# A change to a kernel

A Trainium2 kernel in raw Bass. Each change is traced through the code before it is run; then its result is given, and at the end why.

## The inputs

From the reference program:

~~~python
D_MODEL = 1024
BATCH = 1
SEQ = 256
DEPTH = 2
HEAD_DIM = 64
N_HEADS = 4
BRANCH_WIDTH = N_HEADS * HEAD_DIM
N_BRANCHES = 4
Q_BLOCK = 128
RMS_EPS = 1e-6
DSW_PATTERNS = ((128, 1), (512, 4), (2048, 16))
MLA_Q_RANK = 192
MLA_KV_RANK = 128
MLA_NOPE_DIM = 64
MLA_ROPE_DIM = 32
MLA_V_DIM = 64
ROPE_THETA = 10000.0
NSA_CMP_BLOCK = 32
NSA_CMP_STRIDE = 16
NSA_CMP_HIDDEN = 128
NSA_SEL_BLOCK = 64
NSA_TOP_N = 16
NSA_WINDOW = 512
NSA_KV_DIM = 64
NSA_FORCE_SCORE = 1e9
N_ALIBI_HEADS = 8
D_IN = sum(w for _, w in IN_SPLITS)
N_MIXERS = 2
N_ATTN_LAYERS = (DEPTH + 1) // 2
N_RWKV_LAYERS = DEPTH // 2
DA_HEADS = 8
DA_HEAD_DIM = D_MODEL // (2 * DA_HEADS)
DA_QBLOCK = 128
RMS_EPS_2 = 1e-5
RW_HEAD = 64
RW_HEADS = D_MODEL // RW_HEAD
RW_DECAY_LORA = max(32, int(round(1.8 * D_MODEL ** 0.5 / 32)) * 32)
RW_AAA_LORA = max(32, int(round(1.8 * D_MODEL ** 0.5 / 32)) * 32)
RW_MV_LORA = max(32, int(round(1.3 * D_MODEL ** 0.5 / 32)) * 32)
RW_GN_EPS = 64e-5
MOE_GROUPS = 4
def setup_inputs(seed=0):
    out = dict(first_inputs(seed))
    for name, value in second_inputs(seed + 1).items():
        if name != "x":
            out[name + "_2"] = value
    return out
def setup_inputs(seed=0):
    import zlib
    import numpy as np
    out = dict(_drawn_inputs(seed))
    spreads = {}
    factors = {'mla_q_norm': 7.563,
     'mla_kv_norm': 4.418,
     'nsa_b1': 8.0,
     'nsa_b2': 6.786,
     'b_merge': 8.0,
     'attn_subln_g_2': 6.259,
     'rw_w1_2': 8.0,
     'rw_w2_2': 8.0,
     'rw_a0_2': 5.66,
     'rw_k_k_2': 8.0,
     'rw_k_a_2': 7.034,
     'rw_lnx_g_2': 22.492,
     'rw_lnx_b_2': 24.318,
     'moe_rg_b_2': 8.0,
     'moe_re_b_2': 8.0}
    for name, (base, spread) in spreads.items():
        noise = np.random.default_rng([zlib.crc32(name.encode()), seed]).standard_normal(out[name].shape)
        drawn = base * np.exp(spread * noise) if base else spread * noise
        out[name] = __import__('jax').numpy.asarray(drawn.astype(out[name].dtype))
    for name, factor in factors.items():
        out[name] = (out[name] * factor).astype(out[name].dtype)
    return out
~~~

## The kernel

This version passes the check below. Parts that the changes do not touch are left out, as marked.

~~~python
import math
from contextlib import ExitStack
import numpy as np
import concourse.bass as bass
from concourse import mybir
F = mybir.dt.float32
ALU = mybir.AluOpType
ACT = mybir.ActivationFunctionType
AX = mybir.AxisListType.X
ADD, SUB, MUL, MAX, MIN = ALU.add, ALU.subtract, ALU.mult, ALU.max, ALU.min
P = 128
S = 256
D = 1024
NT = 2
KT = 8
L1 = 2
RING = 4
MORE = 4
# ... lines 19 to 21 left out
E = 32
ALPHA = 4.0 ** 0.25
HORD = (0, 2, 1, 3)
def tables():
# ... lines 26 to 36 left out
        for tt in range(NT):
# ... lines 38 to 40 left out
    per_tile("bc", np.stack([np.where(dist >= 0, -sl_c[h] * dist, NEG) for h in HORD]))
# ... lines 42 to 47 left out
    for tt in range(NT):
# ... lines 49 to 52 left out
    inv = 10000.0 ** (-np.arange(16) / 16.0)
# ... lines 54 to 82 left out
class Done:
    def __init__(self, sem):
        self.sem, self.n, self.at, self.known = sem, 0, {}, False
    def one(self, name=None):
        self.n += 1
        if name is not None:
            self.name(name)
        return self.sem, 1
    def to(self, count, name=None):
# ... lines 92 to 96 left out
    def name(self, name):
        assert not self.known or self.at[name] == self.n, (name, self.at[name], self.n)
        self.at[name] = self.n
    def __call__(self, name):
        return self.sem, self.at[name] if self.known else 1
    def all(self):
        return self.sem, self.n
# ... lines 104 to 120 left out
        self.next, self.free, self.held = 0, [()] * len(self.tiles), set()
# ... lines 122 to 127 left out
        old, self.free[i] = self.free[i], free
# ... lines 129 to 136 left out
        k, _, count = self.at.get(name, (0, None, 16))
# ... lines 138 to 142 left out
def bc(ap, shape):
    return ap.to_broadcast(shape)
def flat(a):
    return a.rearrange("p k s -> p (k s)")
def two(p, w):
# ... lines 148 to 157 stand in the diff
    return ap[:, 0:kt * w].rearrange("p (k n) -> p k n", k=kt)
def memory(nc, T, out, ctx):
    m = Memory()
    tabs = tables()
    def sb(name, w, parts=P):
# ... lines 163 to 166 left out
    m.dve, m.act, m.pool, m.pe = Done(sem("dve_done")), Done(sem("act_done")), Done(sem("pool_done")), Done(sem("pe_done"))
    m.engines = (m.dve, m.act, m.pool, m.pe)
    m.ps = Slots([ctx.enter_context(nc.psum_tensor(f"ps{i}", [P, 1024], F))[:, :] for i in range(4)])
    m.ring = [sb(f"ring{i}", SLOT) for i in range(RING)]
# ... lines 171 to 175 left out
    m.hb = sb("hb", 2 * D).rearrange("p (t d) -> p t d", t=NT)
    m.hT = sb("hT", 2 * D).rearrange("p (k s) -> p k s", k=KT)
    m.mT = sb("mT", 2 * D).rearrange("p (k s) -> p k s", k=KT)
# ... lines 179 to 181 left out
    def carve(w):
        a = arena[:, at[0]:at[0] + w]
        at[0] += w
        assert at[0] <= 21900, at[0]
        return a
    tab = m.tab = {}
# ... lines 188 to 191 left out
        tab[k] = m.tcom[:, o:o + tabs[k].shape[1]]
# ... lines 193 to 195 left out
    m.idn = tab["idn"]
# ... lines 197 to 199 left out
    m.lnr = sb("lnr", 2 * D).rearrange("p (a d) -> p a d", a=2)
# ... lines 201 to 215 left out
        tab[k] = carve(tabs[k].shape[1])
# ... lines 217 to 225 left out
    f.qT, f.kT = (carve(512).rearrange("p (j s) -> p j s", j=2) for _ in range(2))
# ... lines 227 to 233 left out
    f.rT = carve(256)
# ... lines 235 to 248 left out
    d.qT, d.kT = (carve(2048).rearrange("p (h s) -> p h s", h=8) for _ in range(2))
# ... lines 250 to 276 left out
    e.lo = carve(72).rearrange("p (t n) -> p t n", t=NT)
# ... lines 278 to 283 left out
    def big():
        return carve(2048).rearrange("p (k s) -> p k s", k=KT)
    r.rT, r.kT, r.kk, r.aT, r.Lc = (big() for _ in range(5))
    r.vt, r.gt = (carve(2048).rearrange("p (t n) -> p t n", t=NT) for _ in range(2))
    r.bon = carve(32).rearrange("p (t h) -> p t h", t=NT)
    r.pc = carve(32).rearrange("p (k c) -> p k c", k=KT)
    r.st = carve(512).rearrange("p (k n) -> p k n", k=KT)
    mark = at[0]
    r.xx, r.xa, r.lw = (big() for _ in range(3))
    r.xb, r.xc = m.mT, m.hb.rearrange("p t d -> p (t d)").rearrange("p (k s) -> p k s", k=KT)
# ... lines 294 to 303 stand in the diff
    tab, idn, hT, x = m.tab, m.idn, m.hT, m.x
    ps = m.ps
    ps.restart()
    def mm(lst, name=None):
        for n, (o, l, r, first, last) in enumerate(lst):
            i = t.matmul(o, l, r, start=first, stop=last, skip_group_check=True)
            if n == len(lst) - 1:
                i.then_inc(*pe.one(name))
    def mm_to(lst, count, name):
        for n, (o, l, r, first, last) in enumerate(lst):
            i = t.matmul(o, l, r, start=first, stop=last, skip_group_check=True)
            if n == len(lst) - 1:
                i.then_inc(*pe.to(count, name))
    def tr(lst, name=None):
        for n, (o, a, e) in enumerate(lst):
            i = t.transpose(o, a, e)
            if n == len(lst) - 1:
                i.then_inc(*pe.one(name))
    def tile(name, *free):
        p, old = ps.take(name, *free)
        for engine, done in old:
            t.wait_ge(*engine(done))
        return p
# ... lines 327 to 355 left out
    def first_layer(l):
        f, L = m.first, f"l{l} "
        qT, kT, v, gates = f.qT, f.kT, f.v, []
# ... lines 359 to 382 left out
        def score_qk(q, k):
            def go(p, i):
                SL = P * (i + 1)
# ... lines 386 to 430 left out
        for h in range(4):
            j, hh = h // 2, h % 2
# ... lines 433 to 435 left out
        for h in range(4):
            j, hh = h // 2, h % 2
# ... lines 438 to 442 left out
        for i in range(NT):
            tk = slice(i * P, (i + 1) * P)
# ... lines 445 to 456 left out
        def score_b(p, i):
            SL, tk, lst = P * (i + 1), slice(i * P, (i + 1) * P), []
# ... lines 459 to 498 left out
        for i in (1, 0):
            tk = slice(i * P, (i + 1) * P)
# ... lines 501 to 530 left out
        p2 = tile(L + "d sum1", (dve, L + "d s1"))
# ... lines 532 to 582 left out
        for i, _ in parts:
# ... lines 584 to 591 left out
    def diff_attention():
# ... lines 593 to 613 left out
        def back(g, i):
            n = f"da{g}{i} "
            a = (d.Sb, d.S2)[g % 2][i][:, 0:2 * P * (i + 1)]
            p = tile(n + "tr", (act, n + "pt"))
# ... lines 618 to 650 left out
    def moe(l):
        e, M = m.moe, f"moe{l} "
# ... lines 653 to 679 left out
        for half in range(2):
            gather(psum[0][:, 512 * half:512 * half + 512], half, M + f"first gather{half}")
        gates_T(psum[1][:, 0:512], M + "first gatesT")
        for pr in range(E // 2):
# ... lines 684 to 761 left out
            with t.Else():
# ... lines 763 to 787 left out
                t.wait_ge(*act(N1 + "all in"))
# ... lines 789 to 797 left out
        ps.free = [((dve, M + "experts"), (act, M + "experts"))] * 4
        pe.name(M + "end")
        t.wait_ge(*dve(M + "end"))
# ... lines 801 to 807 stand in the diff
                for k in range(4 * half, 4 * half + 4) for i in range(NT)], n)
        def proj(name, ready, src):
# ... lines 810 to 816 left out
        lv = wcols(m.w("rw lora1"), KT, 288)
# ... lines 818 to 856 left out
        p = tile("rw bon", (dve, "rw bon"))
# ... lines 858 to 963 stand in the diff
                p = tile(name, (act, name + " out a"), (dve, name + " out b"))
                t.wait_ge(*dve(f"rw o{i} normed"))
                tr([(p[:, k * P:(k + 1) * P], m.hb[:, i, k * P:(k + 1) * P], idn) for k in range(KT)], name)
# ... lines 967 to 974 left out
    diff_attention()
# ... lines 976 to 1000 stand in the diff
    def after_own():
        if dve.n:
            v.wait_ge(*dve.all())
    def tt(o, a, b, op, name=None):
        after_own()
        v.tensor_tensor(o, a, b, op).then_inc(*dve.one(name))
    def ts(o, a, s1, s2, op0, op1, name=None):
        after_own()
        if op1 is None:
            v.tensor_scalar(o, a, s1, None, op0).then_inc(*dve.one(name))
        else:
            v.tensor_scalar(o, a, s1, s2, op0, op1).then_inc(*dve.one(name))
    def stt(o, a, s, b, op0, op1, name=None):
        after_own()
        v.scalar_tensor_tensor(out=o, in0=a, scalar=s, in1=b, op0=op0, op1=op1).then_inc(*dve.one(name))
    def red(o, a, op, name=None):
        after_own()
        v.tensor_reduce(o, a, AX, op).then_inc(*dve.one(name))
# ... lines 1019 to 1021 left out
    def cp(o, a, name=None):
        after_own()
        v.tensor_copy(o, a).then_inc(*dve.one(name))
    def ms(o, val, name=None):
        after_own()
        v.memset(o, val).then_inc(*dve.one(name))
# ... lines 1028 to 1040 left out
    def scores(n, T, p, Sb, SL, scale, bias, guard):
        s_ = Sb[:, 0:4 * SL]
# ... lines 1043 to 1066 left out
    def first_layer(l):
# ... lines 1068 to 1082 left out
        def y4(i):
# ... lines 1084 to 1178 left out
        o4 = f.ob.rearrange("p t (h n) -> p (t h) n", h=4)
# ... lines 1180 to 1271 left out
        for _, part in parts:
            part()
        for i, _ in parts:
# ... lines 1275 to 1284 left out
    def diff_attention():
# ... lines 1286 to 1300 left out
        def back(g, i):
# ... lines 1302 to 1331 left out
    def route(l):
        e, M = m.moe, f"moe{l} "
        lo, ex, eq, o1, ix = e.lo, e.ex, e.eq, e.k1, e.ix
# ... lines 1335 to 1375 left out
    def moe(l):
        e, M = m.moe, f"moe{l} "
# ... lines 1378 to 1423 left out
        for pr in range(E // 2):
# ... lines 1425 to 1429 left out
            with v.If(many != 0):
# ... lines 1431 to 1450 left out
                with v.Else():
# ... lines 1452 to 1469 left out
                    v.tensor_tensor(acc[:, 1, :], acc[:, 1, :], pt, ADD).then_inc(*dve.to(before + 20, N1 + "all in"))
            with v.Else():
# ... lines 1472 to 1481 left out
                v.tensor_tensor(acc[:, 1, :], acc[:, 1, :], psum[0], ADD).then_inc(*dve.to(before + 20, N1 + "all in"))
        dve.name(M + "experts")
        layer_norm(M, lambda i: acc[:, i, :], 2 if l == 0 else 5, (0, 1), lambda i: M + f"ln{i}")
        dve.name(M + "end")
        v.wait_ge(*pe(M + "end"))
        v.wait_ge(*act(M + "end"))
# ... lines 1488 to 1494 stand in the diff
        ts(xx[:, :, 0:1], hT[:, :, 0:1], -1.0, None, MUL, None)
        tt(xx[:, :, 1:S], hT[:, :, 0:S - 1], hT[:, :, 1:S], SUB)
        def mix(i, dst):
# ... lines 1498 to 1504 left out
        g_, v_ = flat(r.gt), flat(r.vt)
        ka3 = v_.rearrange("p (k s) -> p k s", k=KT)
        v.wait_ge(*act("rw kk"))
# ... lines 1508 to 1517 left out
        for k in range(KT):
            after_own()
            v.tensor_tensor_scan(Lc[:, k, :], tab["rst"], lw[:, k, :], 0.0, MUL, ADD).then_inc(*dve.one())
# ... lines 1521 to 1527 left out
        for n0 in range(0, 4, 2):
            v.wait_ge(*pe(f"rw kk{n0}"))
# ... lines 1530 to 1536 left out
        cp(r.pc, ka3.rearrange("p k (c s) -> p k c s", c=4)[:, :, :, 63], "rw pc")
        tt(flat(aT), flat(aT), flat(kk), MUL)
        v.wait_ge(*act("rw e3"))
# ... lines 1540 to 1623 stand in the diff
            def spread():
                ts(va, va, 1.0 / 64, 64e-5, MUL, ADD, n + " ms")
                v.wait_ge(*act(n + " rms"))
                rec(va, va)
# ... lines 1628 to 1630 left out
            return [lambda: red(mu, h16, ADD), lambda: ts(mu, mu, 1.0 / 64, None, MUL, None), lambda: tt(h16, h16, wide(mu), SUB),
                    lambda: tt(sq, y, y, MUL), lambda: red(va, s16, ADD), spread, lambda: tt(h16, h16, wide(va), MUL), times_g,
                    lambda: tt(y, y, m.lnr[:, 1, :], ADD, f"rw rows{i}"),
# ... lines 1634 to 1668 stand in the diff
            return go
        out_proj("rw", 4, [(i, part(i)) for i in range(NT)])
# ... lines 1671 to 1680 left out
def scalar_program(s, m):
    pe, act, dve = m.pe, m.act, m.dve
    T, tab, x, ps, sml, vcol = m.T, m.tab, m.x, m.ps, m.sml, m.vcol
    def after_own():
        if act.n:
            s.wait_ge(*act.all())
# ... lines 1687 to 1694 left out
    def cp(o, a, name=None):
        after_own()
        s.activation(o, a, ACT.Copy).then_inc(*act.one(name))
# ... lines 1698 to 1833 left out
        for _, part in parts:
            part()
        for i, _ in parts:
# ... lines 1837 to 1841 left out
    def diff_attention():
# ... lines 1843 to 1858 left out
        def back(g, i):
            n = f"da{g}{i} "
            s.wait_ge(*pe(n + "tr"))
            cp(d.PTb[i][:, 0:2 * P * (i + 1)], ps(n + "tr")[:, 0:2 * P * (i + 1)], n + "pt")
# ... lines 1863 to 1884 left out
    def moe(l):
        e, M = m.moe, f"moe{l} "
# ... lines 1887 to 1951 left out
        act.name(M + "end")
        s.wait_ge(*pe(M + "end"))
# ... lines 1954 to 1960 stand in the diff
            for half in range(2):
# ... lines 1962 to 1972 left out
        for n_, dst, bias in (("lw", r.lw, "w0"), ("aT", r.aT, "a0")):
# ... lines 1974 to 1996 left out
        s.wait_ge(*dve("rw pc"))
        for half in range(2):
# ... lines 1999 to 2074 stand in the diff
    s.dma_start(x, T["x"].rearrange("b (t p) d -> p (b t) d", p=P)).then_inc(m.x_landed, 16)
    s.dma_start(m.tcom, T["tcom"]).then_inc(m.consts_landed, 16)
# ... lines 2077 to 2090 left out
def gpsimd_program(g, m):
    pe, act, dve, pool = m.pe, m.act, m.dve, m.pool
    def rows(i):
# ... lines 2094 to 2096 left out
    for l in range(L1):
# ... lines 2098 to 2101 left out
        g.memset(m.first.blk.rearrange("p q a n -> p (q a n)"), 0.0).then_inc(*pool.one(L + "blk zero"))
# ... lines 2103 to 2106 left out
    for l in range(2):
        M = f"moe{l} "
        n = "da" if l == 0 else "rw"
        g.wait_ge(*pe(n + " end"))
        g.wait_ge(*act(n + " end"))
        g.wait_ge(*dve(n + " end"))
        g.memset(m.moe.acc, 0.0).then_inc(*pool.one(M + "acc zero"))
# ... lines 2114 to 2126 stand in the diff
    T, pe, act, dve = m.T, m.pe, m.act, m.dve
    ring, count, free = list(m.ring) + m.moe.lent, [0] * (RING + MORE), [None] * (RING + MORE)
    order = list(range(RING))
    def slot(name, freed):
# ... lines 2131 to 2135 left out
        free[k] = ((pe, freed),)
# ... lines 2137 to 2139 left out
    def cols(name, ap, c0, w, freed, kt=KT):
        k = slot(name, freed)
        count[k] += 1
        y.dma_start(ring[k][:, 0:kt * w], ap[:, kt * c0:kt * (c0 + w)]).then_inc(m.w.sems[k], 16)
# ... lines 2144 to 2146 left out
        for dst, src in parts:
# ... lines 2148 to 2152 left out
        for dst, src in ((m.row, T["rows"]), (m.tfirst, T["tfirst"]), (m.tab["cz0"], T["cz0"]), (m.tab["cz1"], T["cz1"])):
# ... lines 2154 to 2164 left out
        m.n_first = n
# ... lines 2166 to 2198 left out
        for half in range(2):
# ... lines 2200 to 2203 left out
    for half in range(2):
        cols(f"da wo{half}", T["attn_w_o_2"][0], 512 * half, 512, "da out0")
    def experts(l, was):
        M = f"moe{l} "
# ... lines 2208 to 2219 left out
    for half in range(2):
# ... lines 2221 to 2223 left out
           (lambda s: s[0:32, 2048:3072], T["rw_g2_2"][0, 128:160]))
    for half in range(2):
# ... lines 2226 to 2245 stand in the diff
                one(Tally(), m)
                for done in m.engines:
# ... lines 2248 to 2268 left out
_ROWS = (("subln", 128), ("lam", 256), ("mb", 72), ("nb2v", 128))
# ... lines 2270 to 2291 left out
def layout(i):
# ... lines 2293 to 2308 left out
    rows = np.tile(np.concatenate([r[n] for n, _ in _ROWS])[None], (P, 1))
# ... lines 2310 to 2344 left out
~~~

## The check

Each version is built for the chip and then run in the instruction-level simulator with its race detector on. The run must end, and the outputs must be finite and agree with the reference within bounds. A version can fail by a data race, a semaphore race, a deadlock, NaN or inf, wrong values, a read of memory that it has not written, or a refusal by the build. The simulator fills memory that was never written with NaN and refuses most reads of bytes that still belong to an earlier tile. The race detector takes semaphore waits and drains, with what follows from them, as order. Queue order serves between TensorE's matmuls and transposes, except in the row-tile case below; on another engine it does not order a compute instruction's write after an earlier compute instruction's read, whatever the distance. It also counts as data races, when nothing orders them, two engines on one PSUM bank and 32-partition quadrant, reads included; two matmuls from different row tiles of one tiling mode into one bank and quadrant; and two Pool instructions in which different Q7 cores both read or both write the same 16 partitions, the cores being counted from each operand's start partition. A wait on an engine's compute instruction covers its earlier compute instructions. Most reads of SBUF or PSUM bytes last written under another tensor's name are refused, padding included.

## Change 1, to the kernel above

~~~diff
--- before.py
+++ after.py
@@ -148,10 +148,8 @@
     return p.rearrange("p (a n) -> p a n", a=2)[:, :, 0:w]
 def u3(a):
     return a.rearrange("p (u n) -> p u n", n=64)
-def half_of(a, c):
-    return a.rearrange("p (u c n) -> p c u n", c=2, n=64)[64 * c:64 * c + 64, c]
-def rows_of(a, c):
-    return u3(a)[64 * c:64 * c + 64]
+def at_(u):
+    return u % 2 * 8 + u // 2
 def blk_of(a, c, u):
     return a[64 * c:64 * c + 64, u * 64:(u + 1) * 64]
 def wcols(ap, kt, w):
@@ -294,10 +292,9 @@
     r.loT, r.om = carve(256), carve(8)
     r.bT, r.aa = r.aT, r.kk
     at[0] = mark
-    own = carve(5120)
-    r.ones = [own[:, 1024 * i:1024 * i + 1024] for i in range(5)] + [m.lnr[:, 0, :]]
-    r.stb = carve(1024)
+    r.own = [carve(1024) for _ in range(6)]
     r.mu, r.va = ([carve(16) for _ in range(2)] for _ in range(2))
+    r.S = [None, r.st.rearrange("p k n -> p (k n)"), tab["cz1"][:, 0:512], tab["cz1"][:, 512:1024]]
     return m
 def tensor_program(t, m):
     pe, act, dve, pool = m.pe, m.act, m.dve, m.pool
@@ -801,7 +798,7 @@
         t.wait_ge(*act(M + "end"))
     def rwkv():
         r = m.rw
-        B, bd = blocks(m)
+        B = blocks(m)
         for half, n in enumerate(("rw in0", "rw in1")):
             p = tile(n, (dve if half else act, n + " out"))
             tr([(p[:, (k % 4) * 256 + i * P:(k % 4) * 256 + i * P + P], x[:, i, k * P:(k + 1) * P], idn)
@@ -858,106 +855,146 @@
         t.wait_ge(*dve("rw rk"))
         mm([(p[:, i * 512 + 2 * k:i * 512 + 2 * k + 2], r.xa[:, k, i * P:(i + 1) * P], tab["hnd"], True, True)
             for i in range(NT) for k in range(KT)], "rw bon")
-        for half in range(2):
+        def values(half):
             n = f"rw v{half}"
             p = tile(n, (act, n))
             o3 = p.rearrange("p (t n) -> p t n", t=NT)
             t.wait_ge(*m.w.landed(n))
             t.wait_ge(*dve("rw mix2"))
             mm(proj_tok(r.xc, wcols(m.w(n), KT, 512), KT, [o3[:, i, :] for i in range(NT)], slice(0, 512)), n)
-        pe.name("rw mid")
-        t.wait_ge(*dve("rw mid"))
-        t.wait_ge(*act("rw mid"))
-        t.wait_ge(*pool("rw zero"))
-        def pair(n, lhs, rhs, i):
-            p = tile(n, (dve, n))
-            r4 = rhs.rearrange("p (k c n) -> p k c n", k=KT, c=2)
-            mm([(p[64 * c:64 * c + 64, k * P:(k + 1) * P], lhs[:, k, i * P + 64 * c:i * P + 64 * c + 64], r4[:, k, c, :], True, True)
-                for k in range(KT) for c in range(2)], n)
-        for i in range(NT):
-            pl = PLACE[i]
-            t.wait_ge(*act(f"rw{i} spread a"))
-            pair(f"rw{i} N", r.bT, bd[pl["a"]], i)
-            pair(f"rw{i} ak", r.kT, bd[pl["a"]], i)
-            t.wait_ge(*act(f"rw{i} spread b"))
-            pair(f"rw{i} D", r.aa, bd[pl["b"]], i)
-            t.wait_ge(*dve(f"rw{i} spread r"))
-            pair(f"rw{i} rb", r.bT, bd[pl["r"]], i)
-            pair(f"rw{i} rk", r.kT, bd[pl["r"]], i)
-        def prod(n, lhs, rhs, g, *free):
-            p = tile(n, *free)
-            r4 = rhs.rearrange("p (m u n) -> p u m n", m=2, n=64)
-            o4 = p.rearrange("p (u m n) -> p u m n", m=2, n=64)
-            mm([(o4[:, u - 8 * g], lhs[:, u * P:(u + 1) * P], r4[:, u], True, True) for u in range(8 * g, 8 * g + 8)], n)
-        for step in range(4):
-            for i in range(NT):
-                d = B[i]
-                t.wait_ge(*act(f"rw{i} inv{step} bd"))
-                t.wait_ge(*dve(f"rw{i} inv{step} st"))
-                for g in range(2):
-                    for c, lhs, rhs in (("n", d["db"], d["P"]), ("d", d["nb"], d["Q"])):
-                        n = f"rw{i} inv{step} {c}{g}"
-                        prod(n, lhs, rhs, g, (dve, n))
-        for lv_, both in enumerate((True, False)):
-            for i in range(NT):
-                d, n = B[i], f"rw{i} big{lv_} "
-                t.wait_ge(*dve(n + "m"))
-                for g in range(2):
-                    prod(n + f"n{g}", d["db"], d["P"], g, (dve, n + f"n{g}"))
-                    if both:
-                        prod(n + f"d{g}", d["nb"], d["Q"], g, (dve, n + f"d{g}"))
-            for i in range(NT):
-                d, n = B[i], f"rw{i} big{lv_} "
-                t.wait_ge(*act(n + "b"))
-                t.wait_ge(*dve(n + "c"))
-                for g in range(2):
-                    prod(n + f"Y{g}", d["db"], d["P"], g, (dve, n + f"Y{g}"))
-                    if both:
-                        prod(n + f"X{g}", d["nb"], d["Q"], g, (dve, n + f"X{g}"))
-                pe.name(n + "used")
-        for i in range(NT):
-            if i == 0:
-                t.wait_ge(*dve("rw inverted"))
-                t.wait_ge(*act("rw inverted"))
-            for c, src in (("b", r.bT), ("k", r.kT)):
-                n = f"rw{i} {c}tok"
-                p = tile(n, (act, n))
-                tr([(p[:, k * P:(k + 1) * P], src[:, k, i * P:(i + 1) * P], idn) for k in range(KT)], n)
-        for i in range(NT):
-            d, n = B[i], f"rw{i} mv"
-            p = tile(n, (dve, n))
-            mm([(blk_of(p, c, u), blk_of(d["ak"], c, u), blk_of(r.vt[:, i, :], c, u), True, True)
-                for u in range(16) for c in range(2)], n)
-        pe.name("rw pre")
-        t.wait_ge(*dve("rw pre"))
-        t.wait_ge(*act("rw pre"))
-        stb, aa, rT = r.stb, r.aa, r.rT
-        for i in range(NT):
-            d, v_ = B[i], r.vt[:, i, :]
-            for c in range(2):
-                n = f"rw s{i}{c} "
-                rows = slice(64 * c, 64 * c + 64)
-                tk = slice(i * P + 64 * c, i * P + 64 * c + 64)
-                p = tile(n + "mv", (dve, n + "mv"))
-                if i or c:
-                    was = f"rw s{(2 * i + c - 1) // 2}{(2 * i + c - 1) % 2} "
-                    t.wait_ge(*dve(was + "st lo"))
-                    t.wait_ge(*act(was + "st hi"))
-                mm([(p[rows, k * P:(k + 1) * P], aa[:, k, tk], stb[:, k * P:(k + 1) * P], True, True) for k in range(KT)], n + "mv")
-                p2 = tile(n + "y", (act, n + "y"))
-                mm([(p2[rows, k * P:(k + 1) * P], rT[:, k, tk], stb[:, k * P:(k + 1) * P], True, True) for k in range(KT)], n + "y")
-                p2 = tile(n + "st", (dve, n + "st"))
-                so = [(p2[64 * (u % 2):64 * (u % 2) + 64, (u // 2) * 64:(u // 2 + 1) * 64], u) for u in range(16)]
-                mm([(o, blk_of(d["ktok"], c, u), blk_of(v_, c, u), u < 2, False) for o, u in so])
-                p = tile(n + "U", (dve, n + "U"))
-                t.wait_ge(*dve(n + "mv"))
-                mm([(blk_of(p, c, u), blk_of(d["Y"], c, u), blk_of(d["mv"], c, u), True, True) for u in range(16)], n + "U")
-                p = tile(n + "o", (dve, n + "o"))
-                mm([(blk_of(p, c, u), blk_of(d["rk"], c, u), blk_of(v_, c, u), u % 8 == 0, False) for u in range(16)])
-                t.wait_ge(*dve(n + "U"))
-                mm([(o, blk_of(d["btok"], c, u), blk_of(d["U"], c, u), False, True) for o, u in so], n + "st")
-                mm([(blk_of(p, c, u), blk_of(d["rb"], c, u), blk_of(d["U"], c, u), False, True) for u in range(16)], n + "o")
-            pe.name(f"rw tile{i}")
+        def pair(i, n, lhs, rhs):
+            name = f"rw{i} {n}"
+            p = tile(name, (dve, name + " out"))
+            mm([(blk_of(p, c, 8 * a + k), lhs[64 * a:64 * a + 64, k, i * P + 64 * c:i * P + 64 * c + 64],
+                 rhs[64 * a:64 * a + 64, k, i * P + 64 * c:i * P + 64 * c + 64], True, True)
+                for k in range(KT) for c in range(2) for a in range(2)], name)
+        def quads(i, n, lhs, rhs, out, order=None):
+            name = f"rw{i} {n}"
+            p = tile(name, (out, name + " out"))
+            lat, rat, oat = order or (lambda u: u,) * 3
+            mm([(blk_of(p, c, oat(u)), blk_of(lhs, c, lat(u)), blk_of(rhs, c, rat(u)), True, True)
+                for u in range(16) for c in range(2)], name)
+        def step_of(i, step):
+            d = B[i]
+            quads(i, f"inv{step} n", d["d"], d["Y"], dve)
+            quads(i, f"inv{step} d", d["n"], d["X"], dve)
+            if step < 3:
+                quads(i, f"pw{step} n", d["d"], d["n"], act)
+                quads(i, f"pw{step} d", d["n"], d["d"], act)
+        def tokens(i, n, src):
+            name = f"rw{i} {n}"
+            p = tile(name, (act, name))
+            tr([(p[:, k * P:(k + 1) * P], src[:, k, i * P:(i + 1) * P], idn) for k in range(KT)], name)
+        values(0)
+        t.wait_ge(*dve("rw kk out"))
+        for i in range(NT):
+            pair(i, "N", r.bT, r.aa)
+            pair(i, "D", r.aa, r.bT)
+        values(1)
+        for i in range(NT):
+            t.wait_ge(*dve(f"rw{i} D out"))
+            quads(i, "sq n", B[i]["d"], B[i]["n"], act)
+            quads(i, "sq d", B[i]["n"], B[i]["d"], act)
+        for i in range(NT):
+            pair(i, "ak", r.kT, r.aa)
+        for i in range(NT):
+            t.wait_ge(*act(f"rw{i} sq d out"))
+            t.wait_ge(*pool(f"rw{i} X"))
+            step_of(i, 1)
+        t.wait_ge(*act("rw v1"))
+        for i in range(NT):
+            t.wait_ge(*dve(f"rw{i} ak out"))
+            quads(i, "mv", B[i]["ak"], r.vt[:, i, :], act, (at_, lambda u: u, lambda u: u))
+        for i in range(NT):
+            t.wait_ge(*act(f"rw{i} pw1 d out"))
+            t.wait_ge(*dve(f"rw{i} inv1 d out"))
+            step_of(i, 2)
+        for i in range(NT):
+            pair(i, "rb", r.bT, r.rT)
+        for i in range(NT):
+            t.wait_ge(*act(f"rw{i} pw2 d out"))
+            t.wait_ge(*dve(f"rw{i} inv2 d out"))
+            step_of(i, 3)
+        for i in range(NT):
+            pair(i, "rk", r.kT, r.rT)
+        for i in range(NT):
+            t.wait_ge(*dve(f"rw{i} inv3 d out"))
+            quads(i, "T0 n", B[i]["Dm"], B[i]["Y"], act)
+            quads(i, "T0 d", B[i]["Nm"], B[i]["X"], act)
+        for i in range(NT):
+            t.wait_ge(*act(f"rw{i} mv out"))
+            tokens(i, "ktok", r.kT)
+        for i in range(NT):
+            t.wait_ge(*act(f"rw{i} T0 d out"))
+            quads(i, "A0 n", B[i]["X"], B[i]["n"], dve)
+            quads(i, "A0 d", B[i]["Y"], B[i]["d"], dve)
+        for i in range(NT):
+            t.wait_ge(*dve(f"rw{i} A0 d out"))
+            quads(i, "T1", B[i]["E"], B[i]["Y"], act)
+        for i in range(NT):
+            tokens(i, "atok", r.aa)
+            tokens(i, "btok", r.bT)
+        for i in range(NT):
+            t.wait_ge(*act(f"rw{i} T1 out"))
+            quads(i, "A1 n", B[i]["X"], B[i]["n"], dve)
+        for i in range(NT):
+            t.wait_ge(*dve(f"rw{i} A1 n out"))
+            t.wait_ge(*act(f"rw{i} btok"))
+            quads(i, "U", B[i]["Y"], B[i]["mv"], act, (at_, lambda u: u, lambda u: u))
+            name = f"rw{i} W"
+            p = tile(name, (dve, name))
+            mm([(blk_of(p, c, u), blk_of(B[i]["Y"], c, at_(u)), blk_of(B[i]["atok"], c, u), True, True)
+                for u in range(16) for c in range(2)], name)
+        def onto(u, c):
+            return slice(64 * (u % 2), 64 * (u % 2) + 64), slice(512 * c + 64 * (u // 2), 512 * c + 64 * (u // 2) + 64)
+        for i in range(NT):
+            d = B[i]
+            uc = [(u, c) for u in range(16) for c in range(2 - i)]
+            name = f"rw{i} H"
+            p = tile(name, (dve, name))
+            t.wait_ge(*dve(name[:-1] + "W"))
+            mm([(p[onto(u, c)], blk_of(d["W"], c, u), blk_of(d["btok"], c, u), True, True) for u, c in uc], name)
+            name = f"rw{i} G"
+            p = tile(name, (act, name))
+            t.wait_ge(*act(f"rw{i} U out"))
+            mm([(p[onto(u, c)], blk_of(d["ktok"], c, u), blk_of(r.vt[:, i, :], c, u), u < 2, False) for u, c in uc])
+            mm([(p[onto(u, c)], blk_of(d["btok"], c, u), blk_of(d["U"], c, u), False, True) for u, c in uc], name)
+        def reads(i):
+            name = f"rw{i} R"
+            p = tile(name, (dve, name))
+            mm([(p[onto(u, c)], blk_of(B[i]["W"], c, u), blk_of(B[i]["rb"], c, at_(u)), True, True)
+                for u in range(16) for c in range(2)], name)
+        def chunk_own(i):
+            name, d = f"rw{i} y0", B[i]
+            p = tile(name, (act, name))
+            mm([(blk_of(p, c, u), blk_of(d["rk"], c, at_(u)), blk_of(r.vt[:, i, :], c, u), u % 8 == 0, False)
+                for u in range(16) for c in range(2)])
+            mm([(blk_of(p, c, u), blk_of(d["rb"], c, at_(u)), blk_of(d["U"], c, u), False, True)
+                for u in range(16) for c in range(2)], name)
+        def scan(c):
+            name = f"rw scan{c}"
+            p = tile(name, (dve, f"rw S{c + 1}"))
+            t.wait_ge(*dve(f"rw S{c}"))
+            t.wait_ge(*dve(f"rw{c // 2} H"))
+            h = B[c // 2]["H"][:, 512 * (c % 2):512 * (c % 2) + 512]
+            mm([(blk_of(p, a, k), blk_of(h, a, k), blk_of(r.S[c], a, k), True, True) for k in range(KT) for a in range(2)], name)
+        def seen(i, chunks):
+            name = f"rw{i} y1"
+            p = tile(name, (dve, name))
+            t.wait_ge(*dve(f"rw{i} R"))
+            for c in chunks:
+                t.wait_ge(*dve(f"rw S{2 * i + c}"))
+            mm([(blk_of(p, c, 8 * a + k), r.rT[64 * a:64 * a + 64, k, i * P + 64 * c:i * P + 64 * c + 64],
+                 blk_of(r.S[2 * i + c], a, k), True, True) for k in range(KT) for c in chunks for a in range(2)], name)
+        reads(0)
+        scan(1)
+        chunk_own(0)
+        reads(1)
+        scan(2)
+        chunk_own(1)
+        pe.name("rw bulk")
+        seen(0, (1,))
+        seen(1, (0, 1))
         def part(i):
             def go():
                 name = f"rw oT{i}"
@@ -976,25 +1013,20 @@
     moe(0)
     rwkv()
     moe(1)
-PLACE = (dict(a=0, b=2, r=1), dict(a=3, b=0, r=2))
 def blocks(m):
-    r = m.rw
-    spare = [m.ring[k] for k in m.spare]
-    ones, B = list(r.ones), []
+    r, B = m.rw, []
     for i in range(NT):
-        d = {"nd": (flat(m.hb) if i else spare[2][:, 0:2048]), "P": (flat(m.hT) if i else spare[2][:, 2048:4096]),
-             "Q": (flat(m.mT) if i else flat(r.Lc))}
-        for pair, names in (("nd", "ND"), ("P", "nY"), ("Q", "dX")):
+        slot = m.ring[m.spare[i]]
+        d = {"P": slot[:, 0:2048], "rb": slot[:, 2048:3072], "rk": slot[:, 3072:4096], "Q": flat(m.mT if i else r.Lc),
+             "Nm": flat(m.hT)[:, 1024 * i:1024 * i + 1024], "Dm": r.own[3 * i], "E": r.own[3 * i + 1], "ak": r.own[3 * i + 2],
+             "mv": m.hb[:, i, :]}
+        for pair, names in (("P", "nY"), ("Q", "dX")):
             for k in range(2):
                 d[names[k]] = d[pair][:, 1024 * k:1024 * k + 1024]
-        for k in ("rb", "rk", "ak"):
-            d[k] = ones.pop(0)
+        d["U"], d["W"], d["H"], d["G"] = d["n"], d["d"], d["E"], d["X"]
+        d["atok"], d["btok"], d["ktok"] = d["Nm"], d["Dm"], d["ak"]
         B.append(d)
-    bd = [spare[k // 2][:, 2048 * (k % 2):2048 * (k % 2) + 2048] for k in range(4)]
-    for i, d in enumerate(B):
-        d["nb"], d["db"] = (bd[1], bd[3]) if i == 0 else (bd[0], bd[2])
-        d["mv"], d["U"], d["btok"], d["ktok"] = d["n"], d["X"], d["d"], bd[i][:, 0:1024]
-    return B, bd
+    return B
 def vector_program(v, m):
     pe, act, dve, pool = m.pe, m.act, m.dve, m.pool
     tab, x, ps, sml, vcol, rrow = m.tab, m.x, m.ps, m.sml, m.vcol, m.rrow
@@ -1488,7 +1520,7 @@
     def rwkv():
         r = m.rw
         hT, xx, kT, kk, aT, Lc, lw, rT = m.hT, r.xx, r.kT, r.kk, r.aT, r.Lc, r.lw, r.rT
-        B, bd = blocks(m)
+        B = blocks(m)
         v.wait_ge(*pe("rw in1"))
         cp(hT[:, 4:8, :], ps("rw in1").rearrange("p (k s) -> p k s", k=4), "rw in1 out")
         v.wait_ge(*act("rw in0 out"))
@@ -1540,84 +1572,50 @@
         tt(flat(kT), flat(kT), flat(r.xb), MUL)
         tt(flat(aT), flat(aT), flat(r.xb), MUL)
         v.wait_ge(*act("rw e2"))
-        stt(flat(kk), flat(kk), -1.0, flat(lw), MUL, MUL)
+        stt(flat(kk), flat(kk), -1.0, flat(lw), MUL, MUL, "rw kk out")
         v.wait_ge(*pe("rw bon"))
         cp(r.bon, two(ps("rw bon"), 16), "rw bon")
-        dve.name("rw mid")
-        v.wait_ge(*pe("rw mid"))
-        v.wait_ge(*act("rw mid"))
-        v.wait_ge(*pool("rw zero"))
-        ms(r.st.rearrange("p k n -> p (k n)"), 0.0)
-        ms(r.stb, 0.0)
-        def mask(k, parts=slice(0, P)):
-            return bc(tab[k][parts].unsqueeze(1), [parts.stop - parts.start, 16, 64])
-        def pair(i, n, key):
+        def mask(k):
+            return bc(tab[k].unsqueeze(1), [P, 16, 64])
+        def masked(i, n, *outs):
             v.wait_ge(*pe(f"rw{i} {n}"))
-            tt(u3(B[i][n]), u3(ps(f"rw{i} {n}")), mask(key), MUL, f"rw{i} {n}")
-        for i in range(NT):
-            d5 = bd[PLACE[i]["r"]].rearrange("p (k c a n) -> p a k c n", k=KT, c=2, a=2)
-            for hh in range(2):
-                h = slice(64 * hh, 64 * hh + 64)
-                cp(d5[h, hh], rT[h, :, i * P:(i + 1) * P].rearrange("p k (c n) -> p k c n", c=2), f"rw{i} spread r" if hh else None)
-            for n, key in (("N", "mlt"), ("ak", "mlt"), ("D", "mgt"), ("rb", "mle"), ("rk", "mle")):
-                pair(i, n, key)
-        for i in range(NT):
-            d = B[i]
-            for src, dst, one, key in (("N", "n", "Y", "m16"), ("D", "d", "X", "n16")):
-                tt(u3(d[dst]), u3(d[src]), mask(key), MUL, f"rw{i} inv {dst}")
-                tt(u3(d[one]), u3(d[dst]), mask("i64"), ADD)
-            dve.name(f"rw{i} inv0 st")
-        for step in range(4):
+            for dst, key in outs:
+                tt(u3(B[i][dst]), u3(ps(f"rw{i} {n}")), mask(key), MUL, f"rw{i} {dst}")
+            dve.name(f"rw{i} {n} out")
+        def add(i, n, dst):
+            v.wait_ge(*pe(f"rw{i} {n}"))
+            tt(B[i][dst], B[i][dst], ps(f"rw{i} {n}"), ADD, f"rw{i} {n} out")
+        for i in range(NT):
+            masked(i, "N", ("n", "m16"), ("Nm", "m32"))
+            masked(i, "D", ("d", "n16"), ("Dm", "n32"), ("E", "n64"))
+        for i in range(NT):
+            masked(i, "ak", ("ak", "mlt"))
+        for step in (1, 2, 3):
             for i in range(NT):
-                d = B[i]
-                for g in range(2):
-                    us = slice(8 * g, 8 * g + 8)
-                    for c, inv in (("n", "Y"), ("d", "X")):
-                        n = f"rw{i} inv{step} {c}{g}"
-                        p = ps(n).rearrange("p (u m n) -> p m u n", m=2, n=64)
-                        v.wait_ge(*pe(n))
-                        if step < 3:
-                            cp(u3(d[c])[:, us], p[:, 0], n + " pw")
-                        if step:
-                            tt(u3(d[inv])[:, us], u3(d[inv])[:, us], p[:, 1], ADD)
-                        dve.name(n)
-                dve.name(f"rw{i} inv{step + 1} st")
-        for lv, (mn, md) in enumerate((("m32", "n32"), (None, "n64"))):
-            for i in range(NT):
-                d = B[i]
-                v.wait_ge(*pe(f"rw{i} inv3 d1" if lv == 0 else f"rw{i} big0 used"))
-                for c in range(2):
-                    h = slice(64 * c, 64 * c + 64)
-                    tt(half_of(d["db"], c), rows_of(d["D"], c), mask(md, h), MUL)
-                    if mn:
-                        tt(half_of(d["nb"], c), rows_of(d["N"], c), mask(mn, h), MUL)
-                dve.name(f"rw{i} big{lv} m")
-            for i in range(NT):
-                d, n = B[i], f"rw{i} big{lv} "
-                for g in range(2):
-                    us = slice(8 * g, 8 * g + 8)
-                    for c in ("n", "d") if mn else ("n",):
-                        v.wait_ge(*pe(n + f"{c}{g}"))
-                        cp(u3(d[c])[:, us], ps(n + f"{c}{g}").rearrange("p (u m n) -> p m u n", m=2, n=64)[:, 1], n + f"{c}{g}")
-                dve.name(n + "c")
-            for i in range(NT):
-                d, n = B[i], f"rw{i} big{lv} "
-                for g in range(2):
-                    us = slice(8 * g, 8 * g + 8)
-                    for inv in ("Y", "X") if mn else ("Y",):
-                        v.wait_ge(*pe(n + f"{inv}{g}"))
-                        tt(u3(d[inv])[:, us], u3(d[inv])[:, us],
-                           ps(n + f"{inv}{g}").rearrange("p (u m n) -> p m u n", m=2, n=64)[:, 0], ADD, n + f"{inv}{g}")
-        dve.name("rw inverted")
-        for i in range(NT):
-            v.wait_ge(*pe(f"rw{i} mv"))
-            cp(B[i]["mv"], ps(f"rw{i} mv"), f"rw{i} mv")
-        dve.name("rw pre")
-        v.wait_ge(*pe("rw pre"))
-        v.wait_ge(*act("rw pre"))
+                if step == 1:
+                    v.wait_ge(*pool(f"rw{i} X"))
+                add(i, f"inv{step} n", "Y")
+                add(i, f"inv{step} d", "X")
+            if step == 2:
+                for i in range(NT):
+                    masked(i, "rb", ("rb", "mle"))
+        for i in range(NT):
+            masked(i, "rk", ("rk", "mle"))
+        for i in range(NT):
+            v.wait_ge(*pe(f"rw{i} A0 d"))
+            add(i, "A0 n", "Y")
+            add(i, "A0 d", "X")
+        for i in range(NT):
+            add(i, "A1 n", "Y")
+        for i in range(NT):
+            v.wait_ge(*pe(f"rw{i} W"))
+            cp(B[i]["W"], ps(f"rw{i} W"), f"rw{i} W")
+        for i in range(NT):
+            v.wait_ge(*pe(f"rw{i} H"))
+            tt(u3(B[i]["H"]), u3(ps(f"rw{i} H")), mask("i64"), ADD, f"rw{i} H")
         def norm_ops(i):
             y, vt, gt = m.hb[:, i, :], r.vt[:, i, :], r.gt[:, i, :]
-            h16, sq = y.rearrange("p (h n) -> p h n", h=16), B[0]["ak"]
+            h16, sq = y.rearrange("p (h n) -> p h n", h=16), r.own[0]
             s16, mu, va, n = sq.rearrange("p (h n) -> p h n", h=16), r.mu[i], r.va[i], f"rw o{i}"
             def wide(a):
                 return bc(a.unsqueeze(2), [P, 16, 64])
@@ -1634,35 +1632,35 @@
                     lambda: tt(s16, vt.rearrange("p (h n) -> p h n", h=16), wide(r.bon[:, i, :]), MUL),
                     lambda: tt(y, y, sq, ADD), lambda: tt(y, y, gt, MUL, n + " normed")]
         norms = [norm_ops(i) for i in range(NT)]
-        def some(i, n):
-            for _ in range(n if i else 0):
-                if norms[0]:
-                    norms[0].pop(0)()
-        st, s3 = r.st, r.stb.rearrange("p (k a n) -> p k a n", k=KT, a=2)
-        for i in range(NT):
-            d, y = B[i], m.hb[:, i, :]
-            mv, U = d["mv"], d["U"]
-            for c in range(2):
-                n = f"rw s{i}{c} "
-                rows = slice(64 * c, 64 * c + 64)
-                v.wait_ge(*pe(n + "mv"))
-                tt(mv[rows], mv[rows], ps(n + "mv")[rows], ADD, n + "mv")
-                some(i, 1)
-                v.wait_ge(*pe(n + "U"))
-                cp(U[rows], ps(n + "U")[rows], n + "U")
-                some(i, 3)
-                s2 = st.rearrange("p k n -> p (k n)")
-                v.wait_ge(*pe(n + "st"))
-                tt(s2, s2, ps(n + "st")[:, 0:512], ADD, n + "st")
-                tt(st, st, bc(r.pc[:, :, 2 * i + c:2 * i + c + 1], [P, 8, 64]), MUL, n + "decayed")
-                cp(s3[0:64, :, 0], st[0:64], n + "st lo")
-                some(i, 2)
-                v.wait_ge(*pe(n + "o"))
-                v.wait_ge(*act(n + "y"))
-                tt(y[rows], y[rows], ps(n + "o")[rows], ADD, n + "o")
-            dve.name(f"rw tile{i}")
+        def decayed(c, src):
+            tt(r.S[c + 1].rearrange("p (k n) -> p k n", k=KT), src.rearrange("p (k n) -> p k n", k=KT),
+               bc(r.pc[:, :, c:c + 1], [P, KT, 64]), MUL, f"rw S{c + 1}")
+        def state(c):
+            v.wait_ge(*act(f"rw{c // 2} G"))
+            v.wait_ge(*pe(f"rw scan{c}"))
+            s_ = r.S[c + 1]
+            tt(s_, ps(f"rw scan{c}")[:, 0:512], B[c // 2]["G"][:, 512 * (c % 2):512 * (c % 2) + 512], ADD)
+            decayed(c, s_)
+        def reads(i):
+            v.wait_ge(*pe(f"rw{i} R"))
+            rt = rT[:, :, i * P:(i + 1) * P].rearrange("p k (c n) -> p c k n", c=2)
+            tt(rt, rt, ps(f"rw{i} R").rearrange("p (c k n) -> p c k n", c=2, k=KT), ADD, f"rw{i} R")
+        def seen(i, rows):
+            y4 = m.hb[rows, i, :].rearrange("p (k a n) -> p a k n", k=KT, a=2)
+            v.wait_ge(*pe(f"rw{i} y1"))
+            v.wait_ge(*act(f"rw{i} y0"))
+            tt(y4, y4, ps(f"rw{i} y1")[rows].rearrange("p (a k n) -> p a k n", a=2, k=KT), ADD, f"rw{i} y1")
+        v.wait_ge(*act("rw0 G"))
+        decayed(0, B[0]["G"][:, 0:512])
+        reads(0)
+        state(1)
+        reads(1)
+        state(2)
+        seen(0, slice(64, P))
         def part(i):
             def go():
+                if i:
+                    seen(1, slice(0, P))
                 for step in norms[i]:
                     step()
                 oT_out("rw", r.kT, i)
@@ -1954,7 +1952,7 @@
         s.wait_ge(*dve(M + "end"))
     def rwkv():
         r = m.rw
-        B, bd = blocks(m)
+        B = blocks(m)
         s.wait_ge(*pe("rw in0"))
         cp(m.hT[:, 0:4, :], ps("rw in0").rearrange("p (k s) -> p k s", k=4), "rw in0 out")
         def proj_out(name, dst):
@@ -1999,76 +1997,48 @@
             n = f"rw v{half}"
             s.wait_ge(*pe(n))
             cp(r.vt[:, :, 512 * half:512 * half + 512], ps(n).rearrange("p (t n) -> p t n", t=NT), n)
-        act.name("rw mid")
-        s.wait_ge(*pe("rw mid"))
-        s.wait_ge(*dve("rw mid"))
-        s.wait_ge(*m.pool("rw zero"))
-        def spread(dst, src, i, name):
-            d5 = dst.rearrange("p (k c a n) -> p a k c n", k=KT, c=2, a=2)
-            for hh in range(2):
-                h = slice(64 * hh, 64 * hh + 64)
-                cp(d5[h, hh], src[h, :, i * P:(i + 1) * P].rearrange("p k (c n) -> p k c n", c=2), name if hh else None)
-        for i in range(NT):
-            spread(bd[PLACE[i]["a"]], r.aa, i, f"rw{i} spread a")
-            if i:
-                s.wait_ge(*dve("rw0 ak"))
-            spread(bd[PLACE[i]["b"]], r.bT, i, f"rw{i} spread b")
-        for i in range(NT):
-            d = B[i]
-            for c, to in (("n", "nb"), ("d", "db")):
-                s.wait_ge(*dve(f"rw{i} inv {c}"))
-                for h in range(2):
-                    cp(half_of(d[to], h), rows_of(d[c], h))
-            act.name(f"rw{i} inv0 bd")
-        for step in range(4):
-            for i in range(NT):
-                d = B[i]
-                if step < 3:
-                    for g in range(2):
-                        us = slice(8 * g, 8 * g + 8)
-                        for c, to in (("n", "nb"), ("d", "db")):
-                            s.wait_ge(*dve(f"rw{i} inv{step} {c}{g} pw"))
-                            s.wait_ge(*pe(f"rw{i} inv{step} d{g}"))
-                            for h in range(2):
-                                cp(half_of(d[to], h)[:, us], rows_of(d[c], h)[:, us])
-                    act.name(f"rw{i} inv{step + 1} bd")
-        for lv, both in enumerate((True, False)):
-            for i in range(NT):
-                d, n = B[i], f"rw{i} big{lv} "
-                for g in range(2):
-                    us = slice(8 * g, 8 * g + 8)
-                    for c, to, inv in (("n", "db", "X"), ("d", "nb", "Y")) if both else (("n", "db", "X"),):
-                        s.wait_ge(*pe(n + f"{c}{g}"))
-                        for h in range(2):
-                            cp(half_of(d[to], h)[:, us], rows_of(d[inv], h)[:, us])
-                act.name(n + "b")
-        act.name("rw inverted")
-        for i in range(NT):
-            for c, dst in (("b", B[i]["btok"]), ("k", B[i]["ktok"])):
-                s.wait_ge(*pe(f"rw{i} {c}tok"))
-                cp(dst, ps(f"rw{i} {c}tok"), f"rw{i} {c}tok")
-        act.name("rw pre")
-        s.wait_ge(*pe("rw pre"))
-        s.wait_ge(*dve("rw pre"))
+        def out(i, n, dst, mark=" out"):
+            s.wait_ge(*pe(f"rw{i} {n}"))
+            cp(dst, ps(f"rw{i} {n}"), f"rw{i} {n}{mark}")
+        def powers(i, step):
+            s.wait_ge(*pe(f"rw{i} pw{step} d"))
+            out(i, f"pw{step} n", B[i]["n"])
+            out(i, f"pw{step} d", B[i]["d"])
+        for i in range(NT):
+            s.wait_ge(*pe(f"rw{i} sq d"))
+            s.wait_ge(*m.pool(f"rw{i} X"))
+            out(i, "sq n", B[i]["n"])
+            out(i, "sq d", B[i]["d"])
+        for i in range(NT):
+            powers(i, 1)
+        for i in range(NT):
+            out(i, "mv", B[i]["mv"])
+        for i in range(NT):
+            powers(i, 2)
+        for i in range(NT):
+            out(i, "T0 n", B[i]["n"])
+            out(i, "T0 d", B[i]["d"])
+        for i in range(NT):
+            out(i, "ktok", B[i]["ktok"], "")
+        for i in range(NT):
+            out(i, "T1", B[i]["n"])
+        for i in range(NT):
+            out(i, "atok", B[i]["atok"], "")
+            out(i, "btok", B[i]["btok"], "")
+        for i in range(NT):
+            out(i, "U", B[i]["U"])
+        for i in range(NT):
+            s.wait_ge(*pe(f"rw{i} G"))
+            w = 1024 >> i
+            cp(B[i]["G"][:, 0:w], ps(f"rw{i} G")[:, 0:w], f"rw{i} G")
+        for i in range(NT):
+            out(i, "y0", m.hb[:, i, :], "")
         def rms(i):
             s.wait_ge(*dve(f"rw o{i} ms"))
             fn(r.va[i], r.va[i], ACT.Sqrt, f"rw o{i} rms")
-        s3 = r.stb.rearrange("p (k a n) -> p k a n", k=KT, a=2)
-        for i in range(NT):
-            for c in range(2):
-                n = f"rw s{i}{c} "
-                rows = slice(64 * c, 64 * c + 64)
-                s.wait_ge(*pe(n + "y"))
-                cp(m.hb[rows, i, :], ps(n + "y")[rows], n + "y")
-                s.wait_ge(*dve(n + "decayed"))
-                cp(s3[64:128, :, 1], r.st[64:128], n + "st hi")
-                if i == 1 and c == 0:
-                    rms(0)
-            act.name(f"rw tile{i}")
         def part(i):
             def go():
-                if i:
-                    rms(i)
+                rms(i)
                 tile_out(f"rw oT{i}", r.kT, i)
             return go
         out_proj("rw", [(i, part(i)) for i in range(NT)])
@@ -2114,13 +2084,16 @@
         g.wait_ge(*dve(M + "experts"))
         rows(2 if l == 0 else 5)
         if l == 0:
-            for k in m.spare[0:2]:
-                g.wait_ge(*pe(m.spare_free[k]))
-                if pool.n:
-                    g.wait_ge(*pool.all())
-                g.memset(m.ring[k], 0.0).then_inc(*pool.one("rw zero" if k == m.spare[1] else None))
-            g.wait_ge(*dve("rw pre"))
+            g.wait_ge(*dve(M + "end"))
             rows(4)
+            for i in range(NT):
+                d = blocks(m)[i]
+                for src, dst in (("n", "Y"), ("d", "X")):
+                    g.wait_ge(*dve(f"rw{i} {src}"))
+                    if pool.n:
+                        g.wait_ge(*pool.all())
+                    g.tensor_tensor(u3(d[dst]), u3(d[src]), bc(m.tab["i64"].unsqueeze(1), [P, 16, 64]), ADD).then_inc(
+                        *pool.one(f"rw{i} {dst}"))
             g.wait_ge(*dve("rw rows1"))
             rows(3)
 def sync_program(y, m):
@@ -2226,20 +2199,17 @@
         cols(f"rw r{half}", wr[0], 512 * half, 512, f"rw r{half}")
     for half in range(2):
         cols(f"rw v{half}", wr[2], 512 * half, 512, f"rw v{half}")
-    m.spare = [order.pop(0) for _ in range(3)]
-    m.spare_free = {k: free[k][0][1] for k in m.spare}
-    for i, ks in enumerate((m.spare[2:], m.spare[:2])):
-        for k in ks:
-            n = f"rw tile{i}"
-            free[k] = ((dve, n), (act, n), (pe, n))
-            order.append(k)
+    m.spare = [order.pop(0) for _ in range(2)]
+    for k in m.spare:
+        free[k] = ((pe, "rw bulk"),)
+        order.append(k)
     for half in range(2):
         cols(f"rw wo{half}", T["rw_w_o_2"][0], 512 * half, 512, "rw out1")
     experts(1, "rw end")
 def program(nc, T, out):
     with ExitStack() as ctx:
         m = memory(nc, T, out, ctx)
-        m.spare, m.spare_free, m.n_first = [0, 1, 2], {}, 16
+        m.spare, m.n_first = [0, 1], 16
         programs = (sync_program, tensor_program, vector_program, scalar_program, gpsimd_program)
         for _ in range(2):
             for one in programs:
~~~

### Trace

1. Hunks in order.
- Helpers: `half_of` and `rows_of` go, `at_(u) = u%2*8 + u//2` comes.
- Memory: `r.own` is six 1024-column pieces, `r.stb` goes, and `r.S` is `st` plus two halves of `tab["cz1"]`.
- PE: block-diagonal products become 64x64 products; the serial state loop becomes W, H, G, R, y0, scan and y1.
- `blocks`: new aliases, two ring slots instead of three.
- DVE and ACT: new evacuations.
- Pool: the slot memsets become `Y = n + i64` and `X = d + i64`, and `rows(4)` moves earlier.
- Sync: two spare slots, freed by `(pe, "rw bulk")`.

2. Space. Old carve after `mark`: 5120 + 1024 + 32 = 6176 columns. New: 6*1024 + 32 = 6176. The total is unchanged. `own` covers exactly xx, xa, lw (3*2048). The first DVE write there follows `pe("rw0 N")`, which follows the bon matmuls that read xa, and follows the DVE read of lw in "rw kk out". Closed.

3. Do row tiles collide in PSUM? In `pair`, lhs rows start at 64a and output is `blk_of(p, c, 8a+k)`. For a=0 columns 0..511 (bank 0), for a=1 512..1023 (bank 1); the two row tiles never share a bank. `quads`: row 64c, output 64c, so different quadrants. `onto(u,c)`: row tile c, bank c. `scan`: row a, output a. `seen`: row tile a, bank a. All separate.

4. Are accumulation flags right? G starts with `u < 2`: u=0 clears quadrants 0-1 and u=1 clears 2-3, in bank c for each c, before any other u. By the Trainium skill's PSUM page the start clears the bank over the written quadrants, and later non-start writes overwrite clear bits. The btok products then add. y0 starts at u=0 and u=8, one per bank and c. Correct sums.

5. Spare slots. The last four loads shown are r0, r1, v0, v1 on a four-slot ring; the inside of `slot` is left out, but its normal rotation gives r0 and r1 as the two popped. PE used these weights before bon. DVE's first write to `n` waits on `pe("rw0 N")`, later on PE. Could v weights be overwritten? v0 and v1 keep their slots, and wo0/wo1 follow them. Release: the slots hold n, Y, rb, rk, and U. ACT's U is waited by `act(... U out)`, DVE's Y by "A1 n out", rb and rk by the later A0 wait, Pool's Y by `pool(... X)`. The last readers are in `chunk_own(1)`, just before `pe.name("rw bulk")`. `seen` reads rT and S only. Closed.

6. Pool hazards. Pool waits `dve("rw0 n")`, writes Y, waits `dve("rw0 d")`, waits for itself, writes X. ACT overwrites n only after `pe("rw0 sq d")` and `pool("rw0 X")`. PE waits `pool(X)` before inv1; DVE does before its first add. All operands are SBUF, starting at partition 0, so each core keeps its partitions. X for i=0 is the upper Lc, for i=1 upper mT (xb). DVE passed act e3 and e2 before "rw kk out"; after the wait on "rw pc" ACT's printed work writes vt only, up to its wait on `pool("rw0 X")`. Closed.

7. Inversion, i=0. sq gives n^2 and d^2. inv1: `Y += (d^2)^T Y`; pw1 gives fourth powers; inv2, pw2 gives eighth; inv3. pw reads n and d after inv reads them, and ACT writes only after pe "pw d". T0 n goes to n; A0 n reads X, n and A0 d reads Y, d, and DVE waits for A0 d before changing Y. T1 waits A0 d out, A1 adds to Y. This matches the old two big levels.

8. Masks: is raw N times `m16` enough without `mlt`? The table lines are left out. Distinct m16/n16 and m32/n32 pairs fit triangular masks, since plain block masks would be symmetric at 16; whether they are strict stays unseen.

9. Aliases.
- mv in hb: the xc readers v0 and v1 precede it on PE.
- ktok over ak: mv read it before.
- atok over Nm and btok over Dm: T0 reads precede.
- W over d: A0 d precedes.
- H over E: T1 precedes.
- G over X: A1 precedes.
- y0 over mv: U precedes. `sq = own[0]` overwrites btok of tile 0 only after `pe("rw0 y1")`, past all its readers. Each evacuation waits on the later PE instruction.

10. Does `H` for i=1 read unwritten PSUM? Only c=0 is written (bank 0), yet DVE reads all 1024 columns. Bank 1 of that permanent PSUM tensor was filled by earlier tiles: N, U and others use all columns under the same name. The copied half is finite and `scan(2)` reads `512*(2%2)` = columns 0..511. Its last writer was waited through PE. No failure.

11. Recurrence. S1 = pc0*G0[0:512]. scan(1) uses H0[512:1024] with S1, S2 = pc1*(scan + G0[512:1024]). scan(2) uses H1[0:512], S3 = pc2*(scan + G1[0:512]). H = W^T btok + I is the needed transpose for lhs. The first chunk needs no state, so `seen(0, (1,))` writes partitions 64..127 and DVE reads the same. rT gains R after pairs rb/rk; `seen` waits `dve(R)`. The y4 view turns 8a+k into 2k+a. Correct.

12. Deadlock over four PSUM tiles. ak0 takes sq n0's slot, needing pool X0, fed by DVE N0/D0: available. DVE's rb stands after inv2 and before inv3, as on PE. End: H0 G0 H1 G1, R0(H0), scan1(G0), y0_0(H1), R1(G1), scan2(R0), y0_1(scan1), y1_0(y0_0), y1_1(R1). DVE: H0, H1, S1, R0, S2, R1, S3, seen. R1 is issued before scan2 asks for S2, and S2 needs only scan1. ACT: U0, U1, G0, G1, y0s, same as PE. No cycle.

13. `rows(4)` now waits for the moe layer norm's end rather than "rw pre". lnr no longer holds an `ak` block, so its early load hits no printed rwkv use; norms still read lnr[:,1] late, and the wait in `times_g` is untouched. Part 0's rms now runs inside `part`, still after "ms".

14. `tab["cz1"]` as S2/S3: its placement is left out. It is loaded for the first layer, and no printed rwkv line reads it; whether it overlaps an r buffer cannot be shown.

15. Forecast: no printed line yields a fault. The riskiest new access is DVE/ACT reuse of the ring slots up to the next weights, closed by `pe.name("rw bulk")` after `chunk_own(1)`. Residual doubt is in the mask tables and cz1's place. A pass is expected.

Verdict before the run: it passes the check (chance of passing: 79 in 100).

### Result

The version passed the check. It also gave the right result on a Trainium2 chip.

## Why change 1 passed

A near version failed with a data race:

~~~text
PsumBankConflict: PSUM bank conflict (core 0): Activation READ(ps2) and the earlier DVE READ(ps2) both use PSUM bank 4, partitions 0-31, and nothing orders them: the earlier instruction is DVE instruction #715 and engine Activation is only synchronized with DVE instructions through #714.
Prior Instruction I-27950 : DVE TensorTensor wait:S[dve_done]>=918 out=[dt.float32@ring2_set+1024:[[4096, 128], [1, 512]]] in=[dt.float32@ring2_set+1024:[[4096, 128], [1, 512]], dt.float32@ps2_set+64:[[1024, 128], [128, 8], [1, 64]]] op=AluOpType.add  update:S[dve_done]++1
[cut]
~~~

From that version to this one (the hunks that bear on the fault; 2 others are left out):

~~~diff
--- before.py
+++ after.py
@@ -877,12 +877,9 @@
         def step_of(i, step):
             d = B[i]
-            for g in range(2):
-                for c, lhs, rhs in (("n", d["d"], d["P"]), ("d", d["n"], d["Q"])):
-                    n = f"rw{i} inv{step} {c}{g}"
-                    p = tile(n, (dve, n), (act, n))
-                    r4 = rhs.rearrange("p (m u n) -> p u m n", m=2, n=64)
-                    o4 = p.rearrange("p (u m n) -> p u m n", m=2, n=64)
-                    mm([(o4[64 * h:64 * h + 64, u - 8 * g], blk_of(lhs, h, u), r4[64 * h:64 * h + 64, u], True, True)
-                        for u in range(8 * g, 8 * g + 8) for h in range(2)], n)
+            quads(i, f"inv{step} n", d["d"], d["Y"], dve)
+            quads(i, f"inv{step} d", d["n"], d["X"], dve)
+            if step < 3:
+                quads(i, f"pw{step} n", d["d"], d["n"], act)
+                quads(i, f"pw{step} d", d["n"], d["d"], act)
         def tokens(i, n, src):
             name = f"rw{i} {n}"
@@ -1595,20 +1591,13 @@
         for i in range(NT):
             masked(i, "ak", ("ak", "mlt"))
-        for step in (1, 2):
+        for step in (1, 2, 3):
             for i in range(NT):
                 if step == 1:
                     v.wait_ge(*pool(f"rw{i} X"))
-                for g in range(2):
-                    us = slice(8 * g, 8 * g + 8)
-                    for c, inv in (("n", "Y"), ("d", "X")):
-                        n = f"rw{i} inv{step} {c}{g}"
-                        v.wait_ge(*pe(n))
-                        tt(u3(B[i][inv])[:, us], u3(B[i][inv])[:, us], ps(n).rearrange("p (u m n) -> p m u n", m=2, n=64)[:, 1], ADD, n)
+                add(i, f"inv{step} n", "Y")
+                add(i, f"inv{step} d", "X")
             if step == 2:
                 for i in range(NT):
                     masked(i, "rb", ("rb", "mle"))
-        for i in range(NT):
-            add(i, "inv3 n", "Y")
-            add(i, "inv3 d", "X")
         for i in range(NT):
             masked(i, "rk", ("rk", "mle"))
@@ -2013,10 +2002,7 @@
             cp(dst, ps(f"rw{i} {n}"), f"rw{i} {n}{mark}")
         def powers(i, step):
-            for g in range(2):
-                us = slice(8 * g, 8 * g + 8)
-                for c in ("n", "d"):
-                    n = f"rw{i} inv{step} {c}{g}"
-                    s.wait_ge(*pe(f"rw{i} inv{step} d1"))
-                    cp(u3(B[i][c])[:, us], ps(n).rearrange("p (u m n) -> p m u n", m=2, n=64)[:, 0], n)
+            s.wait_ge(*pe(f"rw{i} pw{step} d"))
+            out(i, f"pw{step} n", B[i]["n"])
+            out(i, f"pw{step} d", B[i]["d"])
         for i in range(NT):
             s.wait_ge(*pe(f"rw{i} sq d"))
~~~

The easiest place to break is the doubling loop, where steps 1 and 2 each yield results for two engines (step 3 yields only the inverse update): DVE adds the inverse update, while ACT copies the new powers. `step_of` gives them separate tiles. `quads(i, f"inv{step} n", d["d"], d["Y"], dve)` is read only by DVE's `add`. `quads(i, f"pw{step} n", d["d"], d["n"], act)` is read only by ACT's `powers`. Each PSUM tile is 1024 fp32 columns, two whole banks, so the two drains meet in no bank, and each tile is released by its one reader.

The near version put both products in one tile, with `p = tile(n, (dve, n), (act, n))`. DVE read the `[:, 1]` blocks and ACT the `[:, 0]` blocks, each after waiting on PE alone. The message shows the DVE half: `ps2_set+64` with step 128 is the `m` = 1 block, added into `ring2_set+1024`, which fits Y in a spare slot. ACT's `READ(ps2)` in bank 4 was synchronized only through DVE #714, not #715. Disjoint columns do not help.

The rule is in the message and in the Trainium skill's PSUM page: two engines may not access one bank and quadrant at once, reads included. That page measured ScalarE-read with VectorE-read colliding on trn2.

The trace in hindsight. The forecast was right. No single step decided it. Step 3 tested only TensorE row tiles, and step 7 followed the `inv`/`pw` arithmetic. Neither asked whether ACT and DVE drain one PSUM tile together, the risk that the near run exposes.

Step 2 is false: "5120 + 1024 + 32 = 6176 columns". The `mu`, `va` line makes four carves of 16, or 64, so both totals are 6208; they remain equal.

Step 5's choice of popped slots rested on left-out lines, as did step 8's strictness of the masks and step 14's place of `cz1`. The pass and the correct chip result settle that these did no harm in the runs made.

To carry over. When a change moves PSUM drains between ACT and DVE, list every engine that reads each tile: two readers of one bank and quadrant need an order between them, even on disjoint columns, or separate banks.
